# A change to a kernel

A Trainium2 kernel in Tile. Each change is traced through the code before it is run; then its result is given, and at the end why.

## The inputs

From the reference program:

~~~python
D_MODEL = 2048
BATCH = 1
SEQ = 128
DEPTH = 1
DEC_BATCH = 1
DEC_SEQ = 512
PAST_LEN = 128
GRID_W = 64
N_HEADS = 8
QK_NOPE_DIM = 128
ROPE_DIM = 64
V_DIM = 128
KV_RANK = 256
ATTN_W = N_HEADS * V_DIM
CONV_W = D_MODEL - ATTN_W
CONV_K = 3
Q_COLS = N_HEADS * (QK_NOPE_DIM + ROPE_DIM)
IN_COLS = Q_COLS + KV_RANK + ROPE_DIM + 3 * CONV_W
D_FF = -(-8 * D_MODEL // (3 * 256)) * 256
Q_BLOCK = 128
ROPE_THETA = 10000.0
EPS = 1e-6
kernel_name = "hybrid_mla_shortconv_diffusion_step"
_drawn_inputs = setup_inputs
def setup_inputs(seed: int = 0) -> dict:
    key = jax.random.key(seed)
    ks = jax.random.split(key, 24)
    f32 = jnp.float32
    def nrm(k, shape, s=1.0):
        return jax.random.normal(k, shape, f32) * s
    def gain(k, shape):
        return 1.0 + 0.05 * jax.random.normal(k, shape, f32)
    return {
        'x_prompt': nrm(ks[0], (BATCH, SEQ, D_MODEL)),
        'x_sample': nrm(ks[1], (DEC_BATCH, DEC_SEQ, D_MODEL)),
        'cache_ckv': nrm(ks[2], (DEC_BATCH, DEPTH, PAST_LEN, KV_RANK)),
        'cache_krope': nrm(ks[3], (DEC_BATCH, DEPTH, PAST_LEN, ROPE_DIM)),
        'c': nrm(ks[4], (DEC_BATCH, D_MODEL)),
        'c_ctx': nrm(ks[5], (D_MODEL,)),
        'w_ada': nrm(ks[6], (DEPTH, D_MODEL, 6 * D_MODEL), 0.5 * D_MODEL ** -0.5),
        'b_ada': nrm(ks[7], (DEPTH, 6 * D_MODEL), 0.02),
        'g_norm1': gain(ks[8], (DEPTH, D_MODEL)),
        'w_in': nrm(ks[9], (DEPTH, D_MODEL, IN_COLS), D_MODEL ** -0.5),
        'g_kv': gain(ks[10], (DEPTH, KV_RANK)),
        'w_uk': nrm(ks[11], (DEPTH, KV_RANK, N_HEADS, QK_NOPE_DIM), KV_RANK ** -0.5),
        'w_uv': nrm(ks[12], (DEPTH, KV_RANK, N_HEADS, V_DIM), KV_RANK ** -0.5),
        'w_conv': nrm(ks[13], (DEPTH, CONV_K, CONV_W), CONV_K ** -0.5),
        'g_attn_out': gain(ks[14], (DEPTH, ATTN_W)),
        'g_conv_out': gain(ks[15], (DEPTH, CONV_W)),
        'w_out': nrm(ks[16], (DEPTH, D_MODEL, D_MODEL), D_MODEL ** -0.5),
        'g_norm2': gain(ks[17], (DEPTH, D_MODEL)),
        'w_gate_up': nrm(ks[18], (DEPTH, D_MODEL, 2 * D_FF), D_MODEL ** -0.5),
        'w_down': nrm(ks[19], (DEPTH, D_FF, D_MODEL), D_FF ** -0.5),
        'g_final': gain(ks[20], (D_MODEL,)),
    }
def setup_inputs(seed=0):
    import zlib
    import numpy as np
    out = dict(_drawn_inputs(seed))
    spreads = {}
    factors = {'cache_krope': 3.351, 'g_attn_out': 5.654, 'g_conv_out': 5.62, 'g_norm2': 4.099}
    for name, (base, spread) in spreads.items():
        noise = np.random.default_rng([zlib.crc32(name.encode()), seed]).standard_normal(out[name].shape)
        drawn = base * np.exp(spread * noise) if base else spread * noise
        out[name] = __import__('jax').numpy.asarray(drawn.astype(out[name].dtype))
    for name, factor in factors.items():
        out[name] = (out[name] * factor).astype(out[name].dtype)
    return out
~~~

## The kernel

This version passes the check below.

~~~python
from contextlib import ExitStack
import numpy as np
import concourse.bacc as bacc
import concourse.bass as bass
import concourse.tile as tile
from concourse import mybir
from concourse.bass_utils import run_bass_kernel_spmd
F32 = mybir.dt.float32
F32R = mybir.dt.float32r
AF = mybir.ActivationFunctionType
ALU = mybir.AluOpType
AX = mybir.AxisListType
P = 128
D = 2048
KT = D // P
NH = 8
NOPE = 128
ROPE = 64
KVR = 256
CW = 1024
DFF = 5632
NMID = DFF // P
CHUNK = 4
NCH = NMID // CHUNK
S = 512
C = 128
QK = NOPE + ROPE
SCALE = QK ** -0.5
EPS = 1e-6
GRID_W = 64
NR, NT = 54, 6
NEARLY = 8
GROUPS = [[0]] + [[k, k + 1] for k in range(1, 15, 2)] + [[15]]
RATES = (1.25, 0.0, 1.0, 0.6, 1.6)
LAG = 1
_OFF = {}
_n = 0
for _name, _w in (("bada", 2 * 96), ("g1", 2 * KT), ("g2", 2 * KT), ("gkv", 2),
                  ("gattn", 8), ("gconv", 8), ("gfin", KT), ("wconv", 24), ("ident", P),
                  ("ctx", 2 * P), ("ctxkr", P), ("sel", 4)):
    _OFF[_name] = (_n, _n + _w)
    _n += _w
NCONST = _n
def build(nc, a):
    with tile.TileContext(nc, schedule_with_timeline_sim=True) as tc, ExitStack() as es:
        pool = es.enter_context(tc.tile_pool(name="sb", bufs=1))
        psum = es.enter_context(tc.tile_pool(name="ps", bufs=1, space=bass.MemoryType.PSUM))
        _emit(nc, tc, pool, psum, a)
class _Halves:
    def __init__(self, t0, t1):
        self.t = (t0, t1)
    def __getitem__(self, key):
        return self.t[key[1]][key[0], key[2]]
def _emit(nc, tc, pool, psum, a):
    V, A, T, G = nc.vector, nc.scalar, nc.tensor, nc.gpsimd
    def R(dtype=F32, shape=(P, 2, 320), name="r"):
        return pool.tile(list(shape), dtype, name=name, tag="R", bufs=NR)
    def T1(dtype=F32, shape=(P, 2, 320), name="t1"):
        return pool.tile(list(shape), dtype, name=name, tag="T1", bufs=NT)
    def T2(dtype=F32, shape=(P, 2, 320), name="t2"):
        return pool.tile(list(shape), dtype, name=name, tag="T2", bufs=NT)
    def tagged(tag, shape, bufs, dtype=F32):
        return pool.tile(list(shape), dtype, name=tag, tag=tag, bufs=bufs)
    def small(shape, name, bufs=2):
        return tagged(name, shape, bufs)
    def psA():
        return psum.tile([P, 2, 512], F32, name="psA", tag="psA", bufs=2)
    def psB():
        return psum.tile([P, 512], F32, name="psB", tag="psB", bufs=4)
    def sam(t):
        return t[:, :, 0:256]
    def pro(t):
        return t[:, :, 256:320]
    def row(t):
        return t[:, :, 0:320]
    def two(ap, n):
        return ap.rearrange("p (j n) -> p j n", j=2)
    PARTS = ((0, sam), (1, pro))
    def last_of(engine):
        return next(i for i in reversed(nc.cur_bb.bb.instructions) if i.engine == engine.engine)
    class after:
        def __init__(self, *ins):
            self.c = [tc.issue_after(i) for i in ins]
        def __enter__(self):
            for c in self.c:
                c.__enter__()
        def __exit__(self, *e):
            for c in self.c:
                c.__exit__(*e)
    def split(hi, lo, src):
        A.copy(hi, src)
        return V.tensor_tensor(lo, src, hi.bitcast(F32), op=ALU.subtract)
    def split_mul(hi, lo, src, s):
        A.mul(hi, src, s)
        V.scalar_tensor_tensor(lo, src, s, hi.bitcast(F32), op0=ALU.mult, op1=ALU.subtract)
    def load(src, shape):
        raw = tagged("wr", shape, 3)
        nc.sync.dma_start(raw, src)
        return raw
    def wsplit(raw):
        hi, lo = tagged("wh", raw.shape, 4, F32R), tagged("wl", raw.shape, 4, F32R)
        newest[V] = split(hi, lo, raw).ins
        background()
        return hi, lo
    def mm3(out, w, x, first, last, n=320, halves=(0, 1)):
        for i, (p, q) in enumerate(((0, 0), (0, 1), (1, 0))):
            for j in halves:
                newest[T] = T.matmul(out[:, j, 0:n], w[p], x[q][:, j, 0:n], start=first and i == 0, stop=last and i == 2).ins
    def fetch(dst, src):
        with after(newest[nc.sync]):
            newest[nc.sync] = nc.sync.dma_start(dst, src).ins
    newest = {}
    cc = pool.tile([P, KT, 2], F32, name="cc")
    newest[nc.sync] = nc.sync.dma_start(cc, a["cc"]).ins
    const = pool.tile([P, NCONST], F32, name="const")
    def cst(name, *dims):
        lo, hi = _OFF[name]
        ap = const[:, lo:hi]
        if len(dims) == 2:
            ap = ap.rearrange("p (a b) -> p a b", a=dims[0])
        return ap
    ident = cst("ident")
    bada = cst("bada", 96, 2)
    ones = pool.tile([P, P], F32, name="ones")
    G.memset(ones, 1.0)
    eps = pool.tile([P, 1], F32, name="eps")
    G.memset(eps, EPS)
    sc = pool.tile([P, KT, 2], F32, name="sc")
    scp = R(F32, (P, KT, 32))
    G.memset(scp, 0.0)
    A.activation(sc, cc, AF.Silu)
    A.copy(scp[:, :, 0:2], sc)
    mod1 = pool.tile([P, KT, 2, 2], F32, name="mod1")
    mod2 = pool.tile([P, 64, 2], F32, name="mod2")
    def rstd(ssq, width, halves=(0, 1), out=None, wide=False):
        out = out or R()
        v, t = T2(), T1()
        pa = psA() if wide else None
        ps = {j: pa[:, j, 0:320] if wide else psB()[:, 0:320] for j in halves}
        for j in halves:
            T.matmul(ps[j], ones, ssq[:, j, :], start=True, stop=True)
        for j in halves:
            A.activation(t[:, j, :], ps[j], AF.Ln, bias=eps, scale=1.0 / width)
            V.tensor_scalar(v[:, j, :], ps[j], 1.0 / width, EPS, op0=ALU.mult, op1=ALU.add)
        hs = slice(halves[0], halves[-1] + 1)
        vv, tt, oo = v[:, hs, :], t[:, hs, :], out[:, hs, :]
        A.activation(oo, tt, AF.Exp, scale=-0.5)
        V.tensor_tensor(tt, oo, oo, op=ALU.mult)
        V.scalar_tensor_tensor(tt, tt, -0.5, vv, op0=ALU.mult, op1=ALU.mult)
        V.scalar_tensor_tensor(oo, tt, 1.5, oo, op0=ALU.add, op1=ALU.mult)
        return out
    def add_sq(acc, t, first, e=G):
        if first:
            A.activation(acc, t, AF.Square)
        else:
            q = T2()
            qv = q if len(t.shape) == 3 else q[:, 0, :]
            A.activation(qv, t, AF.Square)
            e.tensor_tensor(acc, acc, qv, op=ALU.add)
    def ada1(g):
        pb = psB()
        for q in range(4):
            if q % 2:
                ws = [T2(F32, (P, 2, 256)) for _ in range(2)]
                for i in range(2):
                    fetch(ws[i], a["ada1"][g, q, :, 2 * i:2 * i + 2])
            else:
                w = tagged("wr", (P, 4, 256), 3)
                fetch(w, a["ada1"][g, q])
                ws = [w[:, 0:2], w[:, 2:4]]
            for i in range(2):
                for j in range(4):
                    T.matmul(pb[32 * j:32 * j + 32, 0:P], scp[:, 4 * q + 2 * i + j // 2, :],
                             ws[i][:, j // 2, (j % 2) * P:(j % 2 + 1) * P], start=q + i == 0, stop=q + i == 4)
        if g == 0:
            fetch(const, a["const"])
        ev = small([P, 256], "ev", 1)
        A.copy(ev[:, 0:P], pb[:, 0:P])
        T.matmul(pb[:, 256:260], ev[:, 0:P], cst("sel"), start=True, stop=True)
        b = const[:, _OFF["bada"][0]:_OFF["bada"][0] + 64].rearrange("p (s k v) -> p k s v", s=2, v=2)[:, g]
        V.tensor_tensor(mod1[:, g], two(pb[:, 256:260], 2), b, op=ALU.add)
        V.scalar_tensor_tensor(mod1[:, g, 1], mod1[:, g, 1], 1.0, cst("g1", KT, 2)[:, g, :], op0=ALU.add, op1=ALU.mult)
    def ada2(b):
        acc = [tagged("acc", (P, 512), 2) for _ in range(2)]
        for q in range(8):
            w = tagged("aw", (P, 2, 512), 2)
            nc.sync.dma_start(w, a["ada2"][b, q])
            for kk in range(2):
                k = 2 * q + kk
                with after(newest[V]):
                    for v in range(2):
                        if k == 0:
                            V.tensor_scalar(acc[v], w[:, kk], sc[:, k, v:v + 1], None, op0=ALU.mult)
                        else:
                            V.scalar_tensor_tensor(acc[v], w[:, kk], sc[:, k, v:v + 1], acc[v],
                                                   op0=ALU.mult, op1=ALU.add)
                yield
        yield
        yield
        with after(newest[T]):
            pb = psB()
            for v in range(2):
                for j in range(4):
                    T.matmul(pb[32 * j:32 * j + 32, v * P:(v + 1) * P], ones[:, 0:32], acc[v][:, j * P:(j + 1) * P],
                             start=True, stop=True)
            ev = small([P, 256], "ev", 1)
            A.copy(ev, pb[:, 0:256])
        yield
        with after(newest[T]):
            for v in range(2):
                T.transpose(pb[:, 256 + v * P:256 + (v + 1) * P], ev[:, v * P:(v + 1) * P], ident)
            col = pb[:, 256:512].rearrange("p (v j x) -> p j v x", v=2, j=4)[:, :, :, 0]
            fs = slice(4 * b, 4 * b + 4)
            V.tensor_tensor(mod2[:, fs, :], col, bada[:, 32 + 4 * b:36 + 4 * b, :], op=ALU.add)
            if 8 <= b < 12:
                g = cst("g2", KT, 2)[:, 4 * (b - 8):4 * (b - 8) + 4, :]
                V.scalar_tensor_tensor(mod2[:, fs, :], mod2[:, fs, :], 1.0, g, op0=ALU.add, op1=ALU.mult)
    def ada2_steps():
        prev = iter(())
        for b in (0, 1, 2, 3, 4, 8, 5, 9, 6, 10, 7, 11, 12, 13, 14, 15):
            gen = ada2(b)
            for _ in range(16):
                next(gen)
                next(prev, None)
                yield b
            prev = gen
        for _ in prev:
            yield b
    steps = ada2_steps()
    credit = [0.0, 0.0]
    def background(rate=None):
        credit[0] += credit[1]
        while credit[0] >= 1:
            credit[0] -= 1
            next(steps, None)
    def rest_of_background():
        for _ in steps:
            pass
    def modulate(xk, sh, sc_):
        hi, lo = R(F32R, (P, 2, 322)), R(F32R, (P, 2, 322))
        for v, f in PARTS:
            split_mul(f(hi), f(lo), f(xk), sc_[:, v:v + 1])
        split(hi[:, :, 320:322], lo[:, :, 320:322], sh.unsqueeze(2).broadcast_to([P, 2, 2]))
        return hi, lo
    def scaled(ps, r, out=None):
        t, c2 = out or T1(), small([P, 2], "c2", 4)
        if isinstance(ps, _Halves):
            for j in range(2):
                V.tensor_tensor(t[:, j, :], ps[:, j, 0:320], r[:, j, :], op=ALU.mult)
                V.tensor_copy(c2[:, j:j + 1], ps[:, j, 320:321])
        else:
            V.tensor_tensor(t, row(ps), r, op=ALU.mult)
            V.tensor_copy(c2, ps[:, :, 320])
        return t, c2
    def finish(ps, r, out=None):
        t, c2 = scaled(ps, r)
        o = R() if out is None else None
        for v, f in PARTS:
            A.activation(f(o) if out is None else out[v], f(t), AF.Identity, bias=c2[:, v:v + 1])
        return o
    hs = []
    part = [None] * NEARLY
    ssq = R()
    ada1(0)
    for gi, ks in enumerate(GROUPS):
        ws = {}
        for k in ks:
            x = T1()
            fetch(x, a["x"][k])
            raw = tagged("aw", (P, NEARLY, P), 2)
            fetch(raw, a["w_early"][k])
            hs.append(modulate(x, mod1[:, k, 0], mod1[:, k, 1]))
            add_sq(ssq, x, k == 0)
            for i in range(2):
                ws[k, i] = wsplit(raw[:, 4 * i:4 * i + 4, :])
        if gi + 1 < len(GROUPS):
            for k in GROUPS[gi + 1]:
                ada1(k)
        for m in range(NEARLY):
            ps = psA()
            for k in ks:
                mm3(ps, [t[:, m % 4, :] for t in ws[k, m // 4]], hs[k], k == ks[0], k == ks[-1], 322)
            if gi == 0:
                part[m] = R(F32, (P, 2, 322))
                V.tensor_copy(part[m], ps[:, :, 0:322])
            else:
                V.tensor_tensor(part[m], ps[:, :, 0:322], part[m], op=ALU.add)
    r1 = rstd(ssq, D)
    cos, sin = R(F32, (P, 2, 256)), R(F32, (P, 2, 256))
    nc.sync.dma_start(cos, a["rope"][0])
    nc.sync.dma_start(sin, a["rope"][1])
    def rope(p):
        o, t = R(), T2(F32, (P, 2, 256))
        V.tensor_tensor(sam(o), sam(p), cos, op=ALU.mult)
        for q in range(4):
            i, o_ = 32 * q, 32 * (q ^ 1)
            V.tensor_tensor(t[o_:o_ + 32], sam(p)[i:i + 32], sin[i:i + 32], op=ALU.mult)
        V.tensor_tensor(sam(o), sam(o), t, op=ALU.add)
        A.copy(pro(o), pro(p))
        return o
    ckv_h, ckv_l = [R(F32R, (P, 640)) for _ in range(2)], [R(F32R, (P, 640)) for _ in range(2)]
    ckvp = pool.tile([P, 2, C], F32, name="ckvp")
    kr_h, kr_l = R(F32R, (P, 640)), R(F32R, (P, 640))
    krp = [pool.tile([P, C], F32, name=f"krp{i}") for i in range(2)]
    qr, qn = [], []
    def early_ckv():
        ps = [finish(part[i], r1) for i in range(2)]
        q = R()
        add_sq(q, ps[0], True)
        add_sq(q, ps[1], False, V)
        rk = rstd(q, KVR)
        ctx = cst("ctx", 2, P)
        for i in range(2):
            n = T1()
            V.scalar_tensor_tensor(n, ps[i], cst("gkv")[:, i:i + 1], rk, op0=ALU.mult, op1=ALU.mult)
            split(ckv_h[i][:, 0:128], ckv_l[i][:, 0:128], ctx[:, i, :])
            split(two(ckv_h[i][:, 128:640], 256), two(ckv_l[i][:, 128:640], 256), sam(n))
            A.copy(two(ckvp[:, i, :], 64), pro(n))
        nc.scalar.dma_start(a["o_ckv"], ckvp)
    def early_kr():
        ko = rope(finish(part[2], r1))
        split(kr_h[:, 0:128], kr_l[:, 0:128], cst("ctxkr"))
        split(two(kr_h[:, 128:640], 256), two(kr_l[:, 128:640], 256), sam(ko))
        for i in range(2):
            G.memset(krp[i], 0.0)
            A.copy(two(krp[i][64 * i:64 * i + 64, :], 64), pro(ko)[64 * i:64 * i + 64])
        nc.scalar.dma_start(a["o_kr"], krp[0][0:64, :])
    def early_qr():
        qr.append(rope(finish(part[3 + len(qr)], r1)))
    def early_qn():
        qn.append(finish(part[7], r1))
    early = [early_ckv, early_kr, early_qr, early_qr, early_qr, early_qr, early_qn]
    def proj(w, xs, pieces=(0, 1), n=320):
        ps = psA()
        for i in pieces:
            raw = load(w[i], (P, 8, P))
            for kk in range(8):
                if kk % 4 == 0:
                    ws = wsplit(raw[:, kk:kk + 4, :])
                mm3(ps, [t[:, kk % 4, :] for t in ws], xs[8 * (i - pieces[0]) + kk], i == pieces[0] and kk == 0,
                    i == pieces[-1] and kk == 7, n)
        return ps
    def seq(t):
        return two(t[:, 0:S], 256), two(t[:, S:640], 64)
    credit[1] = RATES[0]
    wcv = cst("wconv", 8, 3)
    conv = []
    cssq = R()
    for c in range(8):
        z, y = T2(F32, (P, 640)), T2(F32, (P, 640))
        finish(proj(a["w_rest"][3 * c], hs, n=322), r1, seq(z))
        t, c2 = scaled(proj(a["w_rest"][3 * c + 1], hs, n=322), r1)
        for v, f in PARTS:
            V.scalar_tensor_tensor(seq(z)[v], f(t), c2[:, v:v + 1], seq(z)[v], op0=ALU.add, op1=ALU.mult)
        A.mul(y, z, wcv[:, c, 1:2])
        for lo, hi in ((0, S), (S, 640)):
            V.scalar_tensor_tensor(y[:, lo + 1:hi], z[:, lo:hi - 1], wcv[:, c, 0:1], y[:, lo + 1:hi],
                                   op0=ALU.mult, op1=ALU.add)
            V.scalar_tensor_tensor(y[:, lo:hi - 1], z[:, lo + 1:hi], wcv[:, c, 2:3], y[:, lo:hi - 1],
                                   op0=ALU.mult, op1=ALU.add)
        t, c2 = scaled(proj(a["w_rest"][3 * c + 2], hs, n=322), r1, R())
        for v, f in PARTS:
            V.scalar_tensor_tensor(f(t), f(t), c2[:, v:v + 1], seq(y)[v], op0=ALU.add, op1=ALU.mult)
        conv.append(t)
        if early:
            early.pop(0)()
        add_sq(cssq, t, c == 0)
    for h in range(1, NH):
        qn.append(finish(proj(a["w_rest"][23 + h], hs, n=322), r1))
    del hs
    rc = rstd(cssq, CW, out=cssq)
    def kv_pair(pr):
        raw = load(a["w_kv"][pr], (P, 2, 2, 256))
        uk, uv = wsplit(raw[:, 0]), wsplit(raw[:, 1])
        def keys(e):
            cs = slice(e * P, (e + 1) * P)
            ps = psA()
            for r in range(2):
                mm3(ps, [t[:, r, cs] for t in uk], (two(ckv_h[r], 320), two(ckv_l[r], 320)), r == 0, r == 1)
            kh, kl = R(F32R), R(F32R)
            split(kh, kl, row(ps))
            pb = psB()
            for r in range(2):
                T.matmul(pb[:, 0:C], raw[:, 0, r, cs], ckvp[:, r, :], start=r == 0, stop=r == 1)
            kp = small([P, C], "kp")
            A.copy(kp, pb[:, 0:C])
            return kh, kl, kp
        vh, vl = [R(F32R, (P, 5, P)) for _ in range(2)], [R(F32R, (P, 5, P)) for _ in range(2)]
        for t0 in (0, 2, 4):
            n = min(2, 5 - t0)
            pb = psB()
            pv = pb.rearrange("p (t e d) -> p t e d", t=2, e=2)
            for t in range(t0, t0 + n):
                out = pb[:, (t - t0) * 256:(t - t0 + 1) * 256]
                ts = slice(t * P, (t + 1) * P)
                for r in range(2):
                    T.matmul(out, ckv_h[r][:, ts], uv[0][:, r, :], start=r == 0, stop=False)
                    T.matmul(out, ckv_h[r][:, ts], uv[1][:, r, :], start=False, stop=False)
                    T.matmul(out, ckv_l[r][:, ts], uv[0][:, r, :], start=False, stop=r == 1)
            for e in range(2):
                split(vh[e][:, t0:t0 + n, :], vl[e][:, t0:t0 + n, :], pv[:, 0:n, e, :])
        pb = psB()
        for r in range(2):
            T.matmul(pb[:, 0:256], ckvp[:, r, :], raw[:, 1, r, :], start=r == 0, stop=r == 1)
        vp = small([P, 256], "vp")
        A.copy(vp, pb[:, 0:256])
        qp = small([P, C], "qrp")
        A.mul(two(qp, 64), pro(qr[pr]), SCALE)
        return keys, [(vh[e], vl[e], vp[:, e * P:(e + 1) * P]) for e in range(2)], qp
    def q_split(h):
        pr, e = h // 2, h % 2
        qh, ql, qs = R(F32R, (P, S)), R(F32R, (P, S)), R(F32R, (P, S))
        split_mul(two(qh, 256), two(ql, 256), sam(qn[h]), SCALE)
        a0, b0 = 64 * e, 64 * (1 - e)
        split_mul(two(qs[a0:a0 + 64, :], 256), two(qs[b0:b0 + 64, :], 256), sam(qr[pr])[a0:a0 + 64], SCALE)
        qp = small([P, C], "qnp")
        A.mul(two(qp, 64), pro(qn[h]), SCALE)
        return qh, ql, qs, qp
    anchor = []
    def softmax(s, p):
        nm, sm = small([P, 1], "nm", 4), small([P, 1], "sm", 4)
        i = V.tensor_reduce(nm, s, axis=AX.XY if len(s.shape) == 3 else AX.X, op=ALU.max, negate=True)
        anchor[:] = [A.activation(p, s, AF.Exp, bias=nm, accum_out=sm).ins, i.ins]
        V.reciprocal(sm, sm)
        V.tensor_scalar(p, p, sm, None, op0=ALU.mult)
    attn = []
    assq = R()
    def scores(h, k, q, qrp, j):
        kh, kl, kp = k
        qh, ql, qs, qnp = q
        out = []
        for t in (2 * j, 2 * j + 1):
            ts = slice(t * P, (t + 1) * P)
            ps = psA()
            for i, (st, mv) in enumerate(((qh, kh), (qh, kl), (ql, kh), (qs, two(kr_h, 320)), (qs, two(kr_l, 320)))):
                for i2 in range(2):
                    T.matmul(ps[:, i2, 0:320], st[:, ts], mv[:, i2, :], start=i == 0, stop=i == 4)
            p = T1()
            softmax(row(ps), p)
            out.append(p.rearrange("p a b -> p (a b)"))
        if j:
            pb = psB()
            T.matmul(pb[:, 0:C], qnp, kp, start=True, stop=False)
            T.matmul(pb[:, 0:C], qrp, krp[h % 2], start=False, stop=True)
            p = small([P, C], "pp")
            softmax(pb[:, 0:C], p)
            out.append(p)
        return out
    def values(h, v, j, p):
        vh, vl, vp = v
        if j == 0:
            attn.append(R())
        o = attn[h]
        po = psB()
        for k0 in (0, 2, 4):
            n = min(2, 5 - k0)
            pb = psB()
            for k in range(n):
                for t in range(2):
                    T.transpose(pb[:, k * 256 + t * P:k * 256 + (t + 1) * P], p[t][:, (k0 + k) * P:(k0 + k + 1) * P], ident)
            ph, pl = T2(F32R, (P, 2, 256)), T2(F32R, (P, 2, 256))
            split(ph[:, 0:n, :], pl[:, 0:n, :], two(pb, 256)[:, 0:n, :])
            for k in range(n):
                for i, (st, mv) in enumerate(((vh, ph), (vh, pl), (vl, ph))):
                    T.matmul(po[:, 0:256], st[:, k0 + k, :], mv[:, k, :], start=k0 + k == 0 and i == 0,
                             stop=k0 + k == 4 and i == 2)
        A.copy(o[:, j, 0:256], po[:, 0:256])
        if j:
            pb = psB()
            T.transpose(pb[:, 0:C], p[2], ident)
            pt = small([P, C], "pt")
            A.copy(pt, pb[:, 0:C])
            T.matmul(pb[:, 256:256 + C], vp, pt, start=True, stop=True)
            A.copy(pro(o), two(pb[:, 256:256 + C], 64))
            add_sq(assq, o, h == 0)
    def gains(ts, g):
        res = []
        while ts:
            hl = R(F32R), R(F32R)
            split_mul(*hl, ts.pop(0), g[:, len(res):len(res) + 1])
            res.append(hl)
        return res
    credit[1] = RATES[1]
    kv = kv_pair(0)
    k = kv[0](0)
    with after(last_of(A), last_of(V)):
        q = q_split(0)
    late = []
    todo = []
    for h in range(NH):
        for j in range(2):
            p = scores(h, k, q, kv[2], j)
            todo.append((h, kv[1][h % 2], j, p))
            if len(todo) > LAG:
                values(*todo.pop(0))
            if h == 5 and j == 0:
                late = list(anchor)
            if j == 0 and h + 1 < NH:
                with after(*anchor):
                    kv2 = kv_pair(h // 2 + 1) if h % 2 else kv
                    k2, q2 = kv2[0]((h + 1) % 2), q_split(h + 1)
        if h + 1 < NH:
            kv, k, q = kv2, k2, q2
    while todo:
        values(*todo.pop(0))
    def add_gated(ps, r, m):
        t = T1()
        V.tensor_tensor(t, row(ps), r, op=ALU.mult)
        for v, f in PARTS:
            V.scalar_tensor_tensor(f(x1[m]), f(t), mod2[:, m, v:v + 1], f(x1[m]), op0=ALU.mult, op1=ALU.add)
    x1 = []
    credit[1] = RATES[2]
    with after(*late):
        ns = gains(conv, cst("gconv"))
        del conv
        for m in range(KT):
            ps = proj(a["w_out"][m], ns, (0,))
            x1.append(R())
            nc.sync.dma_start(x1[m], a["x"][m])
            add_gated(ps, rc, m)
    with after(last_of(A), last_of(V)):
        ns = gains(attn, cst("gattn"))
    del attn
    ra = rstd(assq, CW, out=assq)
    ssq = R()
    hs = []
    ps2, raw2, ws2 = [], [], []
    def first_two(k):
        if k == 0:
            ps2.extend(_Halves(psB(), psB()) for _ in range(2))
        if k % 8 == 0:
            raw2[:] = [load(a["w_gu"][m, k // 8], (P, 8, P)) for m in range(2)]
        if k % 4 == 0:
            ws2[:] = [wsplit(t[:, k % 8:k % 8 + 4, :]) for t in raw2]
        for m in range(2):
            mm3(ps2[m], [w[:, k % 4, :] for w in ws2[m]], hs[k], k == 0, k == KT - 1, 322)
    credit[1] = RATES[3]
    for m in range(KT):
        add_gated(proj(a["w_out"][m], ns, (1,)), ra, m)
        add_sq(ssq, x1[m], m == 0, G if m < KT - 2 else V)
        hs.append(modulate(x1[m], mod2[:, 16 + m, :], mod2[:, 32 + m, :]))
        if m >= 8:
            first_two(m - 8)
    for k in range(8, KT):
        first_two(k)
    del ns
    r2 = rstd(ssq, D, wide=True)
    def gate(ps, r=None):
        s = R()
        if r is None:
            A.activation(s, row(ps), AF.Silu)
        else:
            t, c2 = scaled(ps, r)
            for v, f in PARTS:
                A.activation(f(s), f(t), AF.Silu, bias=c2[:, v:v + 1])
        return s
    def up(s, ps, r=None):
        if r is None:
            V.tensor_tensor(s, row(ps), s, op=ALU.mult)
        else:
            t, c2 = scaled(ps, r)
            for v, f in PARTS:
                V.scalar_tensor_tensor(f(s), f(t), c2[:, v:v + 1], f(s), op0=ALU.add, op1=ALU.mult)
        hl = T1(F32R), T2(F32R)
        split(*hl, s)
        return hl
    credit[1] = RATES[4]
    mids = [up(gate(ps2[0], r2), ps2[1], r2)]
    del ps2
    def mid(m, r=None):
        n = 320 if r is None else 322
        s = gate(proj(a["w_gu"][2 * m], hs, n=n), r)
        return up(s, proj(a["w_gu"][2 * m + 1], hs, n=n), r)
    def add_down(ps, m):
        for v, f in PARTS:
            V.scalar_tensor_tensor(f(x1[m]), f(ps), mod2[:, 48 + m, v:v + 1], f(x1[m]), op0=ALU.mult, op1=ALU.add)
    def down(c, mids, mps):
        for mp in mps:
            raw = load(a["w_down"][c, mp], (P, 2, CHUNK, P))
            for e in range(2):
                ps = psA()
                ws = wsplit(raw[:, e])
                for kk in range(CHUNK):
                    mm3(ps, [t[:, kk, :] for t in ws], mids[kk], kk == 0, kk == CHUNK - 1)
                add_down(ps, 2 * mp + e)
    mids += [mid(i, r2) for i in range(1, CHUNK)]
    prev, mids = mids, [mid(CHUNK, r2)]
    rest_of_background()
    for mp in range(8):
        for k in (2 * mp, 2 * mp + 1):
            xr, h = T1(), T2()
            V.tensor_tensor(xr, x1[k], r2, op=ALU.mult)
            for v, f in PARTS:
                A.activation(f(h), f(xr), AF.Identity, bias=mod2[:, 16 + k, v:v + 1], scale=mod2[:, 32 + k, v:v + 1])
            hs[k] = R(F32R), R(F32R)
            split(*hs[k], h)
        down(0, prev, (mp,))
    for c in range(1, NCH):
        if c > 1:
            mids = [mid(CHUNK * c)]
            down(c - 1, prev, range(8))
        mids += [mid(CHUNK * c + i) for i in range(1, CHUNK)]
        prev = mids
    ws = []
    for mp in range(8):
        raw = load(a["w_down"][NCH - 1, mp], (P, 2, CHUNK, P))
        for e in range(2):
            hl = [t.rearrange("p a b -> p (a b)")[:, 0:512].rearrange("p (k m) -> p k m", m=P) for t in hs[2 * mp + e]]
            split(*hl, raw[:, e])
            ws.append(hl)
    def rstd_tokens(ssq, n):
        ps, c = psB(), n // P
        v, t, y = (small([P, 3], s)[:, 0:c] for s in ("rv", "rt", "ry"))
        col = ps[:, n:n + c]
        for i in range(c):
            T.matmul(col[:, i:i + 1], ssq[:, i * P:(i + 1) * P], ones[:, 0:1], start=True, stop=True)
        A.activation(t, col, AF.Sqrt, bias=eps, scale=1.0 / D)
        V.tensor_scalar(v, col, 1.0 / D, EPS, op0=ALU.mult, op1=ALU.add)
        V.reciprocal(y, t)
        V.tensor_tensor(t, y, y, op=ALU.mult)
        V.scalar_tensor_tensor(t, t, -0.5, v, op0=ALU.mult, op1=ALU.mult)
        V.scalar_tensor_tensor(y, t, 1.5, y, op0=ALU.add, op1=ALU.mult)
        for i in range(c):
            T.matmul(ps[:, i * P:(i + 1) * P], y[:, i:i + 1].broadcast_to([P, P]), ident, start=True, stop=True)
        return ps[:, 0:n]
    def out_y(ms, cs, n, off, rf):
        o = R(F32, (P, len(ms), n), "o")
        for i, m in enumerate(ms):
            V.scalar_tensor_tensor(two(o[:, i], n // 2), x1[m][:, :, cs], cst("gfin")[:, m:m + 1], two(rf, n // 2),
                                   op0=ALU.mult, op1=ALU.mult)
        nc.sync.dma_start(a["o_y"][:, ms[0]:ms[-1] + 1, off:off + n], o)
    rf = None
    for c0, c1, off in ((128, 320, 0), (0, 128, 384)):
        n = 2 * (c1 - c0)
        fssq = R(F32, (P, n))
        for m in range(KT):
            pb = psB()
            for kk in range(CHUNK):
                for i, (p, q) in enumerate(((0, 0), (0, 1), (1, 0))):
                    T.matmul(two(pb[:, 0:n], n // 2), ws[m][p][:, kk, :], mids[kk][q][:, :, c0:c1],
                             start=kk + i == 0, stop=kk == CHUNK - 1 and i == 2)
            newest[T] = last_of(T)
            for v, lo, hi in ((0, c0, min(c1, 256)), (1, 256, c1)):
                if lo < hi:
                    xo = x1[m][:, :, lo:hi]
                    V.scalar_tensor_tensor(xo, two(pb[:, 0:n], n // 2)[:, :, lo - c0:hi - c0], mod2[:, 48 + m, v:v + 1], xo,
                                           op0=ALU.mult, op1=ALU.add)
            sq = two(fssq if m == 0 else T2(F32, (P, n)), n // 2)
            A.activation(sq, x1[m][:, :, c0:c1], AF.Square)
            newest[V] = last_of(V)
            if m:
                e = V if m > KT - 3 else G
                e.tensor_tensor(two(fssq, n // 2), two(fssq, n // 2), sq, op=ALU.add)
            if off and m == 2:
                with after(newest[T]):
                    rf = rstd_tokens(last, 384)
            if off and m >= 4:
                with after(newest[V]):
                    for i in range((m - 4) * 4 // 3, (m - 3) * 4 // 3):
                        out_y([i], slice(128, 320), 384, 0, rf)
        last = fssq
    rf = rstd_tokens(last, 256)
    for ms in ([0], [1], [2, 3], [4, 5], [6, 7], [8, 9], [10, 11], [12, 13], [14], [15]):
        out_y(ms, slice(0, 128), 256, 384, rf)
def _cols(w, m):
    return np.ascontiguousarray(w.reshape(2, 8, P, m, P).transpose(3, 0, 2, 1, 4))
def _feat(v):
    return v.reshape(-1, P).T
def _select():
    s = np.zeros((P, 4), np.float32)
    for j in range(4):
        for v in range(2):
            s[32 * j + v, 2 * (j % 2) + v] = 1.0
    return s
def _tables():
    rows = S // GRID_W
    row = np.repeat(np.arange(rows, dtype=np.float32), GRID_W)
    col = np.tile(np.arange(GRID_W, dtype=np.float32), rows)
    nf = ROPE // 4
    inv = np.float32(10000.0) ** (-np.arange(nf, dtype=np.float32) / np.float32(nf))
    ang = np.concatenate([row[:, None] * inv, col[:, None] * inv], axis=-1).astype(np.float32)
    cos, sin = np.cos(ang).T, np.sin(ang).T
    return np.ascontiguousarray(np.stack([np.concatenate([cos] * 4), np.concatenate([sin, -sin] * 2)])
                                .reshape(2, P, 2, 256).astype(np.float32))
def _arrays(i):
    i = {k: np.asarray(v) for k, v in i.items()}
    d = {}
    xs, xp = i["x_sample"][0], i["x_prompt"][0]
    x = np.concatenate([xs[:256], xp[:64], xs[256:], xp[64:]])
    d["x"] = np.ascontiguousarray(x.T.reshape(KT, P, 2, 320))
    dup = lambda v: np.repeat(_feat(v)[:, :, None], 2, axis=2).reshape(P, -1)
    ctxT = i["cache_ckv"][0, 0].T
    krT = i["cache_krope"][0, 0].T
    d["const"] = np.ascontiguousarray(np.concatenate([
        dup(i["b_ada"][0]), dup(i["g_norm1"][0]), dup(i["g_norm2"][0]),
        _feat(i["g_kv"][0]), _feat(i["g_attn_out"][0]), _feat(i["g_conv_out"][0]), _feat(i["g_final"]),
        i["w_conv"][0].T.reshape(8, P, 3).transpose(1, 0, 2).reshape(P, -1),
        np.eye(P, dtype=np.float32),
        ctxT.reshape(2, P, P).transpose(1, 0, 2).reshape(P, -1),
        np.concatenate([krT, krT]),
        _select(),
    ], axis=1))
    d["cc"] = np.ascontiguousarray(np.stack([_feat(i["c"][0]), _feat(i["c_ctx"])], axis=2))
    wa = i["w_ada"][0]
    d["ada1"] = np.ascontiguousarray(wa[:, :2 * D].reshape(4, 4, P, 2, KT, P).transpose(4, 0, 2, 1, 3, 5)
                                     .reshape(KT, 4, P, 4, 256))
    d["ada2"] = np.ascontiguousarray(wa[:, 2 * D:].reshape(8, 2, P, 16, 512).transpose(3, 0, 2, 1, 4))
    w = i["w_in"][0]
    o1 = NH * QK
    o2 = o1 + KVR
    o3 = o2 + ROPE
    heads = w[:, :o1].reshape(D, NH, QK)
    kr = w[:, o2:o3]
    early = np.concatenate([w[:, o1:o2], kr, kr, heads[:, :, NOPE:].reshape(D, -1), heads[:, :NEARLY - 7, :NOPE].reshape(D, -1)], axis=1)
    d["w_early"] = np.ascontiguousarray(early.reshape(KT, P, NEARLY, P))
    bg, cg, u = (w[:, o3 + n * CW:o3 + (n + 1) * CW].reshape(D, 8, P) for n in range(3))
    trip = np.stack([u, cg, bg], axis=2).reshape(D, -1)
    d["w_rest"] = _cols(np.concatenate([trip, heads[:, NEARLY - 7:, :NOPE].reshape(D, -1)], axis=1), 39 - NEARLY)
    uk, uv = i["w_uk"][0].reshape(2, P, 4, 256), i["w_uv"][0].reshape(2, P, 4, 256)
    d["w_kv"] = np.ascontiguousarray(np.stack([uk, uv]).transpose(3, 2, 0, 1, 4))
    wo = i["w_out"][0]
    d["w_out"] = _cols(np.concatenate([wo[CW:], wo[:CW]]), KT)
    gu = i["w_gate_up"][0].reshape(D, 2, NMID, P).transpose(0, 2, 1, 3).reshape(D, -1)
    d["w_gu"] = _cols(gu, 2 * NMID)
    d["w_down"] = np.ascontiguousarray(i["w_down"][0].reshape(NCH, CHUNK, P, 8, 2, P).transpose(0, 3, 2, 4, 1, 5))
    d["rope"] = _tables()
    return d
_OUTS = {"o_y": (P, KT, S + C), "o_ckv": (P, 2, C), "o_kr": (ROPE, C)}
def kernel(**inputs):
    arrays = _arrays(inputs)
    nc = bacc.Bacc("TRN2", target_bir_lowering=False, num_devices=1, dynamic_dma_scratch_size=1024)
    aps = {n: nc.dram_tensor(n, v.shape, F32, kind="ExternalInput").ap() for n, v in arrays.items()}
    for n, s in _OUTS.items():
        aps[n] = nc.dram_tensor(n, s, F32, kind="ExternalOutput").ap()
    build(nc, aps)
    res = run_bass_kernel_spmd(nc, [arrays], core_ids=[0]).results[0]
    y = res["o_y"].transpose(1, 0, 2).reshape(D, S + C)
    a, b = y[:, :384].reshape(D, 2, 192), y[:, 384:].reshape(D, 2, P)
    ys = np.ascontiguousarray(np.concatenate([b, a[:, :, :P]], axis=2).reshape(D, S).T)[None]
    yp = np.ascontiguousarray(a[:, :, P:].reshape(D, C).T)[None]
    ckv = np.ascontiguousarray(res["o_ckv"].transpose(2, 1, 0).reshape(C, KVR))[None, None]
    kr = np.ascontiguousarray(res["o_kr"].T)[None, None]
    return yp, ys, ckv, kr
~~~

## The check

Each version is built for the chip and then run in the instruction-level simulator with its race detector on. The run must end, and the outputs must be finite and agree with the reference within bounds. A version can fail by a data race, a semaphore race, a deadlock, NaN or inf, wrong values, a read of memory that it has not written, or a refusal by the build. The simulator fills memory that was never written with NaN and refuses most reads of bytes that still belong to an earlier tile. Tile gives a tile its slot at its first write; tiles of one tag take their slots in the order in which the code first writes them, while other ready work may be reordered; a deadlock over slots is found when the kernel is built. The race detector takes semaphore waits and drains, with what follows from them, as order. Queue order serves between TensorE's matmuls and transposes, except in the row-tile case below; on another engine it does not order a compute instruction's write after an earlier compute instruction's read, whatever the distance. It also counts as data races, when nothing orders them, two engines on one PSUM bank and 32-partition quadrant, reads included; two matmuls from different row tiles of one tiling mode into one bank and quadrant; and two Pool instructions in which different Q7 cores both read or both write the same 16 partitions, the cores being counted from each operand's start partition. A wait on an engine's compute instruction covers its earlier compute instructions. Most reads of SBUF or PSUM bytes last written under another tensor's name are refused, padding included.

## Change 1, to the kernel above

~~~diff
--- before.py
+++ after.py
@@ -28,19 +28,20 @@
 SCALE = QK ** -0.5
 EPS = 1e-6
 GRID_W = 64
-NR, NT = 54, 6
+NR, NT = 55, 6
 NEARLY = 8
-GROUPS = [[0]] + [[k, k + 1] for k in range(1, 15, 2)] + [[15]]
-RATES = (1.25, 0.0, 1.0, 0.6, 1.6)
+GROUPS = [(k, k + 1) for k in range(0, KT, 2)]
+RATES = (1.3, 0.0, 1.3, 0.5, 1.0)
 LAG = 1
 _OFF = {}
-_n = 0
-for _name, _w in (("bada", 2 * 96), ("g1", 2 * KT), ("g2", 2 * KT), ("gkv", 2),
-                  ("gattn", 8), ("gconv", 8), ("gfin", KT), ("wconv", 24), ("ident", P),
-                  ("ctx", 2 * P), ("ctxkr", P), ("sel", 4)):
-    _OFF[_name] = (_n, _n + _w)
-    _n += _w
-NCONST = _n
+def _columns(*names):
+    n = 0
+    for name, w in names:
+        _OFF[name] = (n, n + w)
+        n += w
+    return n
+NFIRST = _columns(("bada1", 2 * 32), ("g1", 2 * KT), ("gkv", 2), ("ctx", 2 * P), ("ctxkr", P), ("sel", 4))
+NCONST = _columns(("bada2", 2 * 64), ("g2", 2 * KT), ("gattn", 8), ("gconv", 8), ("gfin", KT), ("wconv", 24), ("ident", P))
 def build(nc, a):
     with tile.TileContext(nc, schedule_with_timeline_sim=True) as tc, ExitStack() as es:
         pool = es.enter_context(tc.tile_pool(name="sb", bufs=1))
@@ -113,14 +114,15 @@
     cc = pool.tile([P, KT, 2], F32, name="cc")
     newest[nc.sync] = nc.sync.dma_start(cc, a["cc"]).ins
     const = pool.tile([P, NCONST], F32, name="const")
+    const1 = R(F32, (P, NFIRST))
     def cst(name, *dims):
         lo, hi = _OFF[name]
-        ap = const[:, lo:hi]
+        ap = (const1 if name in ("bada1", "g1", "gkv", "ctx", "ctxkr", "sel") else const)[:, lo:hi]
         if len(dims) == 2:
             ap = ap.rearrange("p (a b) -> p a b", a=dims[0])
         return ap
     ident = cst("ident")
-    bada = cst("bada", 96, 2)
+    bada = cst("bada2", 64, 2)
     ones = pool.tile([P, P], F32, name="ones")
     G.memset(ones, 1.0)
     eps = pool.tile([P, 1], F32, name="eps")
@@ -173,11 +175,11 @@
                     T.matmul(pb[32 * j:32 * j + 32, 0:P], scp[:, 4 * q + 2 * i + j // 2, :],
                              ws[i][:, j // 2, (j % 2) * P:(j % 2 + 1) * P], start=q + i == 0, stop=q + i == 4)
         if g == 0:
-            fetch(const, a["const"])
+            fetch(const1, a["const1"])
         ev = small([P, 256], "ev", 1)
         A.copy(ev[:, 0:P], pb[:, 0:P])
         T.matmul(pb[:, 256:260], ev[:, 0:P], cst("sel"), start=True, stop=True)
-        b = const[:, _OFF["bada"][0]:_OFF["bada"][0] + 64].rearrange("p (s k v) -> p k s v", s=2, v=2)[:, g]
+        b = cst("bada1").rearrange("p (s k v) -> p k s v", s=2, v=2)[:, g]
         V.tensor_tensor(mod1[:, g], two(pb[:, 256:260], 2), b, op=ALU.add)
         V.scalar_tensor_tensor(mod1[:, g, 1], mod1[:, g, 1], 1.0, cst("g1", KT, 2)[:, g, :], op0=ALU.add, op1=ALU.mult)
     def ada2(b):
@@ -211,7 +213,7 @@
                 T.transpose(pb[:, 256 + v * P:256 + (v + 1) * P], ev[:, v * P:(v + 1) * P], ident)
             col = pb[:, 256:512].rearrange("p (v j x) -> p j v x", v=2, j=4)[:, :, :, 0]
             fs = slice(4 * b, 4 * b + 4)
-            V.tensor_tensor(mod2[:, fs, :], col, bada[:, 32 + 4 * b:36 + 4 * b, :], op=ALU.add)
+            V.tensor_tensor(mod2[:, fs, :], col, bada[:, 4 * b:4 * b + 4, :], op=ALU.add)
             if 8 <= b < 12:
                 g = cst("g2", KT, 2)[:, 4 * (b - 8):4 * (b - 8) + 4, :]
                 V.scalar_tensor_tensor(mod2[:, fs, :], mod2[:, fs, :], 1.0, g, op0=ALU.add, op1=ALU.mult)
@@ -228,7 +230,7 @@
             yield b
     steps = ada2_steps()
     credit = [0.0, 0.0]
-    def background(rate=None):
+    def background():
         credit[0] += credit[1]
         while credit[0] >= 1:
             credit[0] -= 1
@@ -261,7 +263,8 @@
     hs = []
     part = [None] * NEARLY
     ssq = R()
-    ada1(0)
+    for k in GROUPS[0]:
+        ada1(k)
     for gi, ks in enumerate(GROUPS):
         ws = {}
         for k in ks:
@@ -286,6 +289,7 @@
             else:
                 V.tensor_tensor(part[m], ps[:, :, 0:322], part[m], op=ALU.add)
     r1 = rstd(ssq, D)
+    nc.sync.dma_start(const, a["const"])
     cos, sin = R(F32, (P, 2, 256)), R(F32, (P, 2, 256))
     nc.sync.dma_start(cos, a["rope"][0])
     nc.sync.dma_start(sin, a["rope"][1])
@@ -473,13 +477,10 @@
             T.matmul(pb[:, 256:256 + C], vp, pt, start=True, stop=True)
             A.copy(pro(o), two(pb[:, 256:256 + C], 64))
             add_sq(assq, o, h == 0)
-    def gains(ts, g):
-        res = []
-        while ts:
-            hl = R(F32R), R(F32R)
-            split_mul(*hl, ts.pop(0), g[:, len(res):len(res) + 1])
-            res.append(hl)
-        return res
+    def gain(t, g):
+        hl = R(F32R), R(F32R)
+        split_mul(*hl, t, g)
+        return hl
     credit[1] = RATES[1]
     kv = kv_pair(0)
     k = kv[0](0)
@@ -493,7 +494,7 @@
             todo.append((h, kv[1][h % 2], j, p))
             if len(todo) > LAG:
                 values(*todo.pop(0))
-            if h == 5 and j == 0:
+            if h == 6 and j == 0:
                 late = list(anchor)
             if j == 0 and h + 1 < NH:
                 with after(*anchor):
@@ -510,18 +511,23 @@
             V.scalar_tensor_tensor(f(x1[m]), f(t), mod2[:, m, v:v + 1], f(x1[m]), op0=ALU.mult, op1=ALU.add)
     x1 = []
     credit[1] = RATES[2]
+    na = []
     with after(*late):
-        ns = gains(conv, cst("gconv"))
-        del conv
+        nv = []
+        for k in range(8):
+            nv.append(gain(conv.pop(0), cst("gconv")[:, k:k + 1]))
         for m in range(KT):
-            ps = proj(a["w_out"][m], ns, (0,))
+            ps = proj(a["w_out"][m], nv, (0,))
             x1.append(R())
             nc.sync.dma_start(x1[m], a["x"][m])
             add_gated(ps, rc, m)
-    with after(last_of(A), last_of(V)):
-        ns = gains(attn, cst("gattn"))
-    del attn
-    ra = rstd(assq, CW, out=assq)
+            if m >= 8:
+                with after(last_of(A), last_of(V)):
+                    na.append(gain(attn.pop(0), cst("gattn")[:, m - 8:m - 7]))
+            if m == 12:
+                with after(newest[T]):
+                    ra = rstd(assq, CW, out=assq)
+    del nv
     ssq = R()
     hs = []
     ps2, raw2, ws2 = [], [], []
@@ -536,14 +542,14 @@
             mm3(ps2[m], [w[:, k % 4, :] for w in ws2[m]], hs[k], k == 0, k == KT - 1, 322)
     credit[1] = RATES[3]
     for m in range(KT):
-        add_gated(proj(a["w_out"][m], ns, (1,)), ra, m)
+        add_gated(proj(a["w_out"][m], na, (1,)), ra, m)
         add_sq(ssq, x1[m], m == 0, G if m < KT - 2 else V)
         hs.append(modulate(x1[m], mod2[:, 16 + m, :], mod2[:, 32 + m, :]))
         if m >= 8:
             first_two(m - 8)
     for k in range(8, KT):
         first_two(k)
-    del ns
+    del na
     r2 = rstd(ssq, D, wide=True)
     def gate(ps, r=None):
         s = R()
@@ -654,9 +660,9 @@
             if off and m == 2:
                 with after(newest[T]):
                     rf = rstd_tokens(last, 384)
-            if off and m >= 4:
+            if off and 4 <= m < KT - 2:
                 with after(newest[V]):
-                    for i in range((m - 4) * 4 // 3, (m - 3) * 4 // 3):
+                    for i in range((m - 4) * KT // 10, (m - 3) * KT // 10):
                         out_y([i], slice(128, 320), 384, 0, rf)
         last = fssq
     rf = rstd_tokens(last, 256)
@@ -691,14 +697,17 @@
     dup = lambda v: np.repeat(_feat(v)[:, :, None], 2, axis=2).reshape(P, -1)
     ctxT = i["cache_ckv"][0, 0].T
     krT = i["cache_krope"][0, 0].T
-    d["const"] = np.ascontiguousarray(np.concatenate([
-        dup(i["b_ada"][0]), dup(i["g_norm1"][0]), dup(i["g_norm2"][0]),
-        _feat(i["g_kv"][0]), _feat(i["g_attn_out"][0]), _feat(i["g_conv_out"][0]), _feat(i["g_final"]),
-        i["w_conv"][0].T.reshape(8, P, 3).transpose(1, 0, 2).reshape(P, -1),
-        np.eye(P, dtype=np.float32),
+    bada = dup(i["b_ada"][0])
+    d["const1"] = np.ascontiguousarray(np.concatenate([
+        bada[:, :64], dup(i["g_norm1"][0]), _feat(i["g_kv"][0]),
         ctxT.reshape(2, P, P).transpose(1, 0, 2).reshape(P, -1),
         np.concatenate([krT, krT]),
         _select(),
+    ], axis=1))
+    d["const"] = np.ascontiguousarray(np.concatenate([
+        bada[:, 64:], dup(i["g_norm2"][0]), _feat(i["g_attn_out"][0]), _feat(i["g_conv_out"][0]), _feat(i["g_final"]),
+        i["w_conv"][0].T.reshape(8, P, 3).transpose(1, 0, 2).reshape(P, -1),
+        np.eye(P, dtype=np.float32),
     ], axis=1))
     d["cc"] = np.ascontiguousarray(np.stack([_feat(i["c"][0]), _feat(i["c_ctx"])], axis=2))
     wa = i["w_ada"][0]
~~~

### Trace

1. The hunks, in order.
 - `NR` goes from 54 to 55. `GROUPS` becomes eight pairs, and `RATES` changes.
 - `_columns` splits the constants into `const1` (an R tile) and `const`. `bada` becomes `bada2`.
 - `ada1` fetches `const1`. `ada1(0)` and `ada1(1)` precede group 0. `const` is loaded after `r1`.
 - `gains` becomes `gain`. `late` is taken at h == 6.
 - The `attn` gains move into m = 8..15 of the first w_out loop, and `ra` into m = 12.
 - `out_y` spreads over m = 4..13. The host arrays are split.

2. Layout. NFIRST = 64+32+2+256+128+4 = 486, and the host's `const1` concatenates bada[:, :64], g1, gkv, ctx, ctxkr, sel in that order. NCONST = 128+32+8+8+16+24+128 = 344, in the host order bada[:, 64:], g2, gattn, gconv, gfin, wconv, ident. Old `bada[:, 32 + 4 * b...]` over 96 pairs equals new `bada[:, 4 * b...]` over pairs 32..95. The `bada1` view has 2·16·2 = 64 columns. The values match.

3. Is `const` read before its DMA is emitted? In the groups, `ada1` reads sel, bada1 and g1, all routed to `const1`. `background()` runs in `wsplit`, but `credit[1]` is 0.0 until after the load, so no `ada2` step reads ident, bada2 or g2 early. wconv comes later. `const1` is fetched inside `ada1(0)`, before its first reader. Writer precedes reader for every name.

4. SBUF bytes, because growth meets a tight pool. The widest R tile is 2·322·4 = 2576, padded to 2592; `const1` needs 1944 and fits.
 - R 55·2592 = 142560; T1 and T2 15360 each; wr 12288; wh and wl 8192 each; aw 8192; acc 4096. Sum 214240.
 - cc 128, sc 128, mod1 256, mod2 512, ones 512, eps 32, const 1376, ckvp 1024, krp 1024. Sum 219232.
 - ev 1024, c2 128, kp 1024, vp 2048, qrp 1024, qnp 1024, nm 128, sm 128, pp 1024, pt 1024, rv/rt/ry 192. Sum 228000.
 The Trainium skill's SBUF page gives 224 KiB active, 229376 bytes. With the 1024 of `dynamic_dma_scratch_size` set aside, at most 228352 remain, so at most 352 are spare. The old total was 227360: one R slot more (2592), less `const` shrinking by 1952. It fits, narrowly, if nothing unseen reserves more.

5. R slots, first part. With 32 hs, 8 part, ssq and const1 there are 42 at the end of the groups. After `r1`: hs 32, part 8, r1, const1, cos, sin, cssq = 45.
 - c = 0 adds conv and four transients and four ckv tiles while two parts leave: peak 52, then 48. c = 1 peaks at 52, then const1 leaves: 49. c = 5 peaks at 54, then cos and sin leave. After c = 7 the count is 53.
 - qn[1], qn[2] reach 55; does qn[3] deadlock? Its `scaled` result sits in T1 (six slots) and frees psA; c2 has four, for h = 3..6. The h = 7 matmuls need only a psA and weights, and they end the last reads of hs. Slots then free.

6. R slots in w_out. nv 16, attn 8, assq and rc make 26. At m = 15: x1 16, nv 16, na 14, one attn, two norms = 49, plus 2 = 51, within 55. In the second loop x1 16, na 16, ra, ssq leave 21: ten hs pairs and one half. `modulate` for m = 10 stalls, but the projections through m = 15 need no hs slot, and `first_two` there reads only hs[0..7]. na is released after m = 15. No cycle.

7. Do the new rates emit mod2 before its readers? A block at order index i writes mod2 at background step 16(i+1)+4. First phase: 96+28 = 124 wsplits at 1.3 give 161.2, so nine blocks are done, b = 0..3 included. Attention adds 0. First w_out: 32 at 1.3 reaches 202.8, so indices 0..11 are done (step 196), which cover all shifts and scales read by `modulate`. Fields 48..63 are read in `down`, after `rest_of_background()`. Closed.

8. Can `ada2` hold a psB while `first_two` needs all four? Its transposes are issued after `newest[T]`; if that were a `first_two` matmul waiting on the slot, a cycle would form. In the second loop, steps are floor(0.8+0.5n) beyond 202. Index 12 takes pb at step 211, n = 17 (m = 8, kk = 0), and reads it at step 212, n = 19. That n = 19 is the first `wsplit` in `first_two(0)`, before any of its `mm3` calls, so `newest[T]` is the last matmul of projection 8, in psA. pb is freed. Index 13 takes pb at 227, while this phase ends at 222; ps2's readers are emitted before that. No cycle, by one wsplit.

9. `ra` at m = 12: assq is complete after the `values` calls. `rstd` takes two of four psB, and `after(newest[T])` points at a psA matmul. It runs before `add_gated(..., ra, m)`. Its in-place output is written after the matmuls read assq, a dependency Tile tracks.

10. Moved gains: `attn.pop(0)` eight times over m = 8..15 pairs with gattn columns 0..7. `last_of(A)`, `last_of(V)` name earlier instructions, so the edges only point backwards. `late` at h == 6 is a later but equally earlier-in-code anchor.

11. Group 0 as a pair: `first` is k == 0, `last` is k == 1, and four wsplits fill the four wh slots, as in every later pair. `ada1` runs for all sixteen g. PSUM start flags match.

12. `out_y`: i runs over (m-4)·16//10 to (m-3)·16//10; m = 4 gives 0, m = 13 gives 14 and 15. All sixteen appear once, on columns 128:320, which the second pass does not alter.

13. Weighing: no fault is found. The riskiest access is the psB taken by `ada2` near `first_two(0)`, closed by the background call in `ws2[:] = [wsplit(...)...]` preceding its `mm3`. The few spare bytes, at most 352, are the other risk. A pass is forecast.

Verdict before the run: it passes the check (chance of passing: 80 in 100).

### Result

The version passed the check.

## Why change 1 passed

A near version read memory that it had not written, or went out of bounds:

~~~text
RuntimeError: Attempt to read data for sbuf tensor mod1_74 (id: 13) accessed memory that's uninitialized
~~~

From that version to this one:

~~~diff
--- before.py
+++ after.py
@@ -264,5 +264,6 @@
     part = [None] * NEARLY
     ssq = R()
-    ada1(0)
+    for k in GROUPS[0]:
+        ada1(k)
     for gi, ks in enumerate(GROUPS):
         ws = {}
~~~

The pass most easily breaks at `GROUPS = [(k, k + 1) for k in range(0, KT, 2)]`, which puts k = 1 into the first group. Inside the loop, `ada1` runs only for `GROUPS[gi + 1]`, so it covers k = 2 to 15 and never reaches group 0. `for k in GROUPS[0]:` with `ada1(k)` runs it for 0 and 1 before the loop, so all sixteen columns `mod1[:, g]` are written ahead of `modulate(x, mod1[:, k, 0], mod1[:, k, 1])`.

The near version kept `ada1(0)` alone. Then nothing anywhere writes `mod1[:, 1]`, yet the k = 1 trip of group 0 reads it. The message names tensor `mod1_74` as uninitialized, which matches this; it does not name the reading instruction, but k = 1 is the only column without a writer. In the passing kernel before the change, group 0 was `[0]`, and k = 1 fell to the `GROUPS[gi + 1]` call of the first trip.

The rule, that for most reads the bytes must be written before their first read, comes from the check and the message. What a chip would read in that column was not run.

The trace in hindsight. The forecast was right. The deciding fact is step 11's "`ada1` runs for all sixteen g", with step 1's note that `ada1(0)` and `ada1(1)` precede group 0. The trace gives it one clause, and step 3's writer check covers the constants only; step 13 ranks the `ada2` psB and the few spare bytes above it. Recounted: 228000 bytes against at most 228352, 53 R slots after c = 7, 161.2 and 202.8 background steps, n = 17 and n = 19, and `out_y` covering all sixteen i. The pass settles the doubts on space and on slot cycles for this build.

To carry over. When a software-pipelined loop's first group is enlarged, list every index the prologue and the in-loop prefetch produce, and check that each index of the first group has a writer before its first read.
